# A change to a kernel

A Trainium2 kernel in raw Bass. Each change is traced through the code before it is run; then its result is given, and at the end why.

## The inputs

From the reference program:

~~~python
D_MODEL = 1024
BATCH = 1
SEQ = 256
DEPTH = 1
MIX_WIDTH = D_MODEL
CONV_WIDTH = MIX_WIDTH // 2
FFT_WIDTH = MIX_WIDTH - CONV_WIDTH
GROUP_DIM = 64
CONV_HEADS = CONV_WIDTH // GROUP_DIM
FFT_GROUPS = FFT_WIDTH // GROUP_DIM
IN_PROJ_WIDTH = 3 * CONV_WIDTH + FFT_WIDTH
CONV_K = 3
MEM_LEN = 256
XATTN_HEADS = 4
XATTN_HEAD_DIM = D_MODEL // XATTN_HEADS
N_EXPERTS = 32
TOP_K = 4
D_EXPERT = D_MODEL
SWIGLU_LIMIT = 7.0
SWIGLU_ALPHA = 1.702
ROW_BLOCK = 128
EPS = 1e-5
DEPTH_2 = 4
N_MIXERS = 3
ROPE_THETA = 500000.0
EPS_2 = 1e-6
Q_BLOCK = 128
MASK_VALUE = -1e30
A_HEADS = 8
A_HEAD_DIM = D_MODEL // A_HEADS // 2
A_V_DIM = 2 * A_HEAD_DIM
A_ROT = A_HEAD_DIM // 4
B_HEADS = 16
B_Q_RANK = 384
B_KV_RANK = 256
B_NOPE = 64
B_ROPE = 32
B_V = 64
C_GROUPS = ((128, 1), (512, 4), (2048, 16))
C_HEADS = 16
C_HEAD_DIM = 64
C_ROT = C_HEAD_DIM // 4
C_BLOCK = 64
FFN_DIM = -(-8 * D_MODEL // (3 * 256)) * 256
N_A = (DEPTH_2 + 2) // 3
N_B = (DEPTH_2 + 1) // 3
N_C = DEPTH_2 // 3
def setup_inputs(seed=0):
    out = dict(first_inputs(seed))
    for name, value in second_inputs(seed + 1).items():
        if name != "x":
            out[name + "_2"] = value
    return out
def setup_inputs(seed=0):
    import zlib
    import numpy as np
    out = dict(_drawn_inputs(seed))
    spreads = {}
    factors = {'norm_xattn': 8.0,
     'b_gate_up': 3.304,
     'b_down': 2.682,
     'final_norm_2': 2.829,
     'a_lambda_q2_2': 3.265,
     'a_subln_2': 3.262,
     'b_q_norm_2': 8.0,
     'b_kv_norm_2': 8.0}
    for name, (base, spread) in spreads.items():
        noise = np.random.default_rng([zlib.crc32(name.encode()), seed]).standard_normal(out[name].shape)
        drawn = base * np.exp(spread * noise) if base else spread * noise
        out[name] = jnp.asarray(drawn.astype(out[name].dtype))
    for name, factor in factors.items():
        out[name] = (out[name] * factor).astype(out[name].dtype)
    return out
~~~

## The kernel

This version passes the check below. Parts that the changes do not touch are left out, as marked.

~~~python
import math
import numpy as np
import concourse.bass as bass
from concourse import mybir
from contextlib import ExitStack
F32 = mybir.dt.float32
F32R = mybir.dt.float32r
I32 = mybir.dt.int32
ALU = mybir.AluOpType
ACT = mybir.ActivationFunctionType
AX = mybir.AxisListType
D = 1024
S = 256
P = 128
KB = D // P
NT = S // P
HALF = D // 2
CB = HALF // P
# ... lines 19 to 32 stand in the diff
    cols = []
    def put(name, a):
        a = np.asarray(a, np.float64).reshape(P, -1)
        CONST[name] = (sum(c.shape[1] for c in cols), a.shape[1])
        cols.append(a)
# ... lines 38 to 46 stand in the diff
    put("cs_b", rope_table(32, 0, 16))
    q, k = np.arange(S)[:, None], np.arange(S)[None, :]
    near = np.abs(q - k) <= 64
# ... lines 50 to 78 left out
CONSTS = const_table()
# ... lines 80 to 92 left out
N_PRE = 28
# ... lines 94 to 104 left out
N_POST = _at
def program(nc, x, mem, consts, dft, params, pre, post, router, bgu, bdown, wgu, wdn, out):
    ctx = ExitStack()
    with ctx:
        def sb(name, shape, dt=F32):
            return ctx.enter_context(nc.sbuf_tensor(name, shape, dt))
# ... lines 111 to 116 stand in the diff
        hid_lo = sb("hid_lo", [P, 4, S], F32R)
        w_hi = sb("w_hi", [P, SR, UW], F32R)
        w_lo = sb("w_lo", [P, SR, UW], F32R)
        ring = sb("ring", [P, R, UW])
        con = sb("con", [P, CONSTS.shape[1]])
        par = sb("par", [P, NPARAM])
        big_at = -(-nc.sbuf_base // 32) * 32
        big = sb("big", [P, 9 * 2048])
# ... lines 125 to 127 left out
        root = sb("root", [P, S])
        rstd = sb("rstd", [P, S])
        eps1 = sb("eps1", [P, 1])
# ... lines 131 to 136 stand in the diff
            return con[:, a:a + n]
        def g(name, k=0):
            return par[:, PARAM[name] + k:PARAM[name] + k + 1]
        def blocks(a, w=S):
            return a.rearrange("p (b n) -> p b n", n=w)
        def f32(a):
            return a.bitcast(F32)
        def area(at, n):
            return big[:, at * 256:(at + n) * 256]
        ones, ident = c("ones"), c("ident")
        s_x, s_mem, s_const = sem("x_loaded"), sem("mem_loaded"), sem("const_loaded")
# ... lines 148 to 156 stand in the diff
        s_osp = sem("att_out_rounded")
        s_evac = sem("tile_evacuated")
        s_xadd = sem("residual_added")
        s_sq, s_sum, s_root, s_rstd, s_norm = (sem(n) for n in ("norm_squared", "norm_summed", "norm_root", "norm_rstd", "norm_ready"))
        s_link = sem("dve_step")
        s_raw, s_rot = sem("rope_raw"), sem("rope_rotated")
        s_fpq, s_fpe, s_fy = sem("fft_seq_done"), sem("fft_seq_copied"), sem("fft_group_done")
        s_sc, s_max, s_exp, s_prob, s_tr, s_pt, s_pv, s_o = (sem("att_" + n) for n in ("scores", "max", "exp", "prob", "turned", "probt", "pv", "out"))
        s_sig = sem("ffn_sigmoid")
        s_out = sem("out_written")
# ... lines 167 to 174 left out
        POST_PH = Phase(post_in, post_hi, post_lo, post_done, N_POST)
# ... lines 176 to 180 left out
        def split_act(act, ph, u, i=0, per=0):
# ... lines 182 to 188 left out
        def split_dve(dve, ph, u, i=0, per=0):
# ... lines 190 to 194 left out
        def wait_unit(pe, ph, u, i=0, per=0):
            pe.wait_ge(ph.lo, u + 1 + i * per)
        def products(pe, out, w, x, k0, k1, start, stop, **kw):
            for k in range(k0, k1):
                (wh, wl), (xh, xl) = w(k), x(k)
                pe.matmul(out, wh, xh, start=start and k == k0, stop=False, **kw)
                pe.matmul(out, wh, xl, start=False, stop=False, **kw)
                mm = pe.matmul(out, wl, xh, start=False, stop=stop and k == k1 - 1, **kw)
            return mm
# ... lines 204 to 214 left out
        def norm_ready(eng, j, k=None):
# ... lines 216 to 268 left out
        link = Link()
# ... lines 270 to 280 left out
        def project(pe, ph, u, t, kind, src, kc=KB, i=0, per=0, tper=None):
# ... lines 282 to 285 left out
            for h in range(2):
                if kind == "T":
                    mm = products(pe, o[:, h * S:(h + 1) * S], lambda k: (wh[:, k, h * P:(h + 1) * P], wl[:, k, h * P:(h + 1) * P]), lambda k: src[k], 0, kc, True, True)
                else:
                    mm = products(pe, o[:, h * S:(h + 1) * S], lambda k: (src[k][0][:, h * P:(h + 1) * P], src[k][1][:, h * P:(h + 1) * P]), lambda k: (wh[:, k, :], wl[:, k, :]), 0, kc, True, True)
            mm.then_inc(ph.done, 1)
        def tile_done(eng, ph, u, i=0, per=0):
# ... lines 293 to 316 left out
            STAGES.append(dict(pe=pe, act=act, dve=dve, sp=sp))
        def loads(ph, dram, u0, n, width=UW):
            def run(sp):
# ... lines 320 to 327 stand in the diff
            def run(act):
                for u in range(u0, u0 + n):
                    split_act(act, ph, u + SR)
            return run
        def copy_stage(name, ph, dram, u0, kinds, src, src_ready, dests, kc=KB):
# ... lines 333 to 373 left out
        def attention(name, heads, groups, twins, q, k, v, pv_parts, o_dst, scale, ready, masks=None, coef=None, o_free=None):
# ... lines 375 to 385 left out
            W = groups * S
# ... lines 387 to 410 left out
            def turn(pe, h):
                pe.wait_ge(s_prob, base["prob"] + h + 1)
                if groups > 1 and h >= 1:
                    pe.wait_ge(s_pt, base["pt"] + h)
                if groups == 1 and h >= 2:
                    pe.wait_ge(s_pt, base["pt"] + h - 1)
                for ch in range(W // P):
                    for t in range(NT):
                        mm = pe.transpose(tbank(h, ch // 2)[:, (ch % 2) * S + t * P:(ch % 2) * S + (t + 1) * P],
                                          pr(h)[:, t, ch * P:(ch + 1) * P], ident)
                mm.then_inc(s_tr, 1)
# ... lines 422 to 494 left out
            def turned(act, h):
                act.wait_ge(s_tr, base["tr"] + h + 1)
                if h >= 1:
                    act.wait_ge(s_pv, base["pv"] + h)
                for j in range(groups):
                    ins = act.activation(probt[:, j * 512:(j + 1) * 512], tbank(h, j)[:, :], ACT.Copy)
                ins.then_inc(s_pt, 1)
# ... lines 502 to 539 left out
        def rope_stage(name, ph, dram, u0, spec, src, src_ready, rot, tabs, kc=KB, times=1, step=0):
# ... lines 541 to 771 left out
        def first_splits(ph, sp=None):
# ... lines 773 to 819 left out
        n_conv = norm_stage("conv", yc, (his[0:4], los[0:4]), ("g_conv", 0), HALF, eps1, lambda eng, k: eng.wait_ge(s_conv, 1), lambda dve: dve.wait_ge(pre_done, 16))
        n_fft = norm_stage("fft", yf, (his[4:8], los[4:8]), ("g_fft", 0), HALF, eps1, lambda eng, k: eng.wait_ge(s_fpe, CB + k + 1), none)
# ... lines 822 to 824 left out
        o_n = attention("xattn", 4, 1, 1,
# ... lines 826 to 828 left out
                        lambda n: (ht[:, 2 * n:2 * n + 2, :], hl[:, 2 * n:2 * n + 2, :]), 256 ** -0.5, lambda pe: pe.wait_ge(s_evac, t_q))
        t = resid_stage("w_o", PRE_PH, pre, PRE["w_o"], hts, lambda pe, o_n=o_n: pe.wait_ge(s_o, o_n))
# ... lines 831 to 929 stand in the diff
                for q_ in range(2):
                    for k in range(4):
                        mm = pe.transpose(bank[4 + 2 * t_ + q_][:, k * P:(k + 1) * P], hm[:, 4 * q_ + k, t_ * P:(t_ + 1) * P], ident)
                    mm.then_inc(s_ht, 1)
            pe.wait_ge(s_mc, 48)
            rw = rtr_s[:, :].rearrange("p (k n) -> p k n", n=E)
            for t_ in range(NT):
                for k in range(KB):
                    mm = pe.matmul(bank[1][:, t_ * E:(t_ + 1) * E], hm[:, k, t_ * P:(t_ + 1) * P], rw[:, k, :], start=(k == 0), stop=(k == KB - 1))
            mm.then_inc(s_lg, 1)
            pe.wait_ge(s_gt, 1)
# ... lines 941 to 1019 stand in the diff
                act.activation(h2[:, q_ // 2, (q_ % 2) * 512:(q_ % 2 + 1) * 512], bank[4 + q_][:, :], ACT.Copy).then_inc(s_h2, 1)
            act.wait_ge(s_lm, 1)
            for t_ in range(NT):
# ... lines 1023 to 1082 stand in the diff
            for t_ in range(NT):
                ins = dve.max(top8[:, t_, :], logit[:, t_, :])
            link(ins, dve)
            for t_ in range(NT):
                dve.tensor_scalar(st_[:, 4 + t_:5 + t_], top8[:, t_, 0:1], -1.0, None, ALU.mult).then_inc(s_lm, 1) if t_ else \
# ... lines 1088 to 1090 left out
            for t_ in range(NT):
                ins = dve.tensor_scalar(more[:, t_, :], logit[:, t_, :], top8[:, t_, TOP - 1:TOP], None, ALU.is_gt)
# ... lines 1093 to 1097 left out
            ins = dve.tensor_scalar(st_[:, 0:2], st_[:, 0:2], -1.0, float(TOP), ALU.mult, ALU.add)
            link(ins, dve)
            cur = 0
            for sh in (1, 2, 4, 8, 16):
                link(dve.tensor_tensor(eqs[1 - cur][:, :, 16:48], eqs[cur][:, :, 16:48], eqs[cur][:, :, 16 - sh:48 - sh], ALU.add), dve)
                cur = 1 - cur
            for t_ in range(NT):
# ... lines 1105 to 1110 stand in the diff
            link(dve.tensor_reduce(st_[:, 8:10], gates, AX.X, ALU.add), dve)
            link(dve.reciprocal(st_[:, 10:12], st_[:, 8:10]), dve)
            for t_ in range(NT):
                ins = dve.tensor_scalar(gates[:, t_, :], gates[:, t_, :], st_[:, 10 + t_:11 + t_], None, ALU.mult)
            link(ins, dve)
            dve.memset(over[:, 60:61], 0.0).then_inc(s_gt, 1)
            dve.wait_ge(s_ps, 1)
# ... lines 1118 to 1212 stand in the diff
        n_fin = norm_stage("first_final", xts, xts, ("norm_final", 0), D, eps1, moe_stage, none)
        src_wait = lambda eng, k: norm_ready(eng, n_fin, k)
        sl = dict(sq=sem("subln_squared"), sm=sem("subln_summed"), rt=sem("subln_root"), rd=sem("subln_ready"), nm=sem("subln_scaled"), hi=sem("subln_rounded"))
        sl_n = [0]
        for l in range(4):
            n_a = norm_stage(f"attn{l}", xts, (his, los), ("attn", 8 * l), D, eps2, src_wait, none)
            a_ready = lambda pe, n_a=n_a: norm_ready(pe, n_a)
            if l in (0, 3):
# ... lines 1221 to 1240 left out
                def sub_pe(pe, k=sl_n[0], o_n=o_n):
                    pe.wait_ge(s_o, o_n)
                    for h in range(8):
                        pe.wait_ge(sl["sq"], 8 * k + h + 1)
                        mm = pe.matmul(bank[h // 2][:, (h % 2) * S:(h % 2 + 1) * S], ones, sq[:, h, :], start=True, stop=True)
# ... lines 1246 to 1308 left out
        stage(sp=last_sp)
# ... lines 1310 to 1332 left out
def lay_out(inputs):
# ... lines 1334 to 1349 left out
    def gate_up(w, f):
        return w.reshape(KB, P, 2, f // P, P).transpose(3, 1, 0, 2, 4).reshape(f // P, P, UW)
    def rows(w):
        return w.reshape(-1, 2, P, D).transpose(0, 2, 1, 3).reshape(-1, P, UW)
# ... lines 1354 to 1374 left out
    params = np.concatenate([
        col(a["norm_mix"][0]), col(a["norm_mem"][0]), col(a["norm_xattn"][0]), col(a["norm_ffn"][0]), col(a["norm_final"]),
        col(a["g_conv_out"][0]), col(a["g_fft_out"][0]), col(a["conv_w"][0].reshape(-1)), col(a["attn_norm_2"].reshape(-1)),
        col(a["ffn_norm_2"].reshape(-1)), col(a["final_norm_2"]), col(a["b_q_norm_2"].reshape(-1)), col(a["b_kv_norm_2"].reshape(-1)),
        col(a["a_subln_2"].reshape(-1)), rep(np.concatenate([a["b_router"][0]] * 2)), rep(lam)], 1)
    return {
# ... lines 1381 to 1389 stand in the diff
    import concourse.bacc as bacc
    from concourse.bass_utils import run_bass_kernel_spmd
# ... lines 1392 to 1400 left out
~~~

## The check

Each version is built for the chip and then run in the instruction-level simulator with its race detector on. The run must end, and the outputs must be finite and agree with the reference within bounds. A version can fail by a data race, a semaphore race, a deadlock, NaN or inf, wrong values, a read of memory that it has not written, or a refusal by the build. The simulator fills memory that was never written with NaN and refuses most reads of bytes that still belong to an earlier tile.

## Change 1, to the kernel above

~~~diff
--- before.py
+++ after.py
@@ -19,14 +19,16 @@
 GROUP = 64
 E = 32
 TOP = 4
-CAP = P
-ITEMS = E + 8
+CAP = 64
+LEVELS = S // CAP
+ITEMS = E + 16
 FB = 22
 EPS1, EPS2 = 1e-5, 1e-6
 LIMIT, ALPHA = 7.0, 1.702
 R = 4
 SR = 2
 UW = 2048
+MSLOTS = 12
 MASKED = -1e30
 CONST = {}
 def const_table():
@@ -38,9 +40,10 @@
     put("ones", np.ones((P, P)))
     put("ident", np.eye(P))
     put("before", np.triu(np.ones((P, P)), 1))
-    put("slot", np.tile(np.arange(2 * P), (P, 1)))
-    put("expert", np.arange(P)[:, None])
-    put("mod32", np.arange(P)[:, None] % E == np.arange(E)[None, :])
+    put("slot", np.tile(np.arange(CAP), (P, 2)))
+    put("code", (E + np.arange(P))[:, None])
+    put("expert", (np.arange(P) % E)[:, None])
+    put("limit", (CAP * (1 + np.arange(P) // E))[:, None])
     put("rot_ac", rotation(64, 0, 8))
     put("cs_ac", rope_table(64, 0, 8))
     put("rot_b", rotation(32, 0, 16))
@@ -111,6 +114,7 @@
         def sem(name):
             return ctx.enter_context(nc.semaphore(name))
         xt = sb("xt", [P, KB, S])
+        ht_at = -(-nc.sbuf_base // 32) * 32
         ht = sb("ht_hi", [P, KB, S], F32R)
         hl = sb("ht_lo", [P, KB, S], F32R)
         hid_hi = sb("hid_hi", [P, 4, S], F32R)
@@ -131,6 +135,7 @@
         eps2 = sb("eps2", [P, 1])
         small = sb("small", [P, 64])
         items = sb("items", [1, 1 + 2 * ITEMS], I32)
+        UNIT = UW * 4
         bank = [ctx.enter_context(nc.psum_tensor(f"bank{b}", [P, 512], F32)) for b in range(8)]
         def c(name):
             a, n = CONST[name]
@@ -148,9 +153,8 @@
         s_eps = sem("eps_set")
         pre_in = [sem(f"pre_in{i}") for i in range(R)]
         pre_done, pre_hi, pre_lo = sem("pre_unit_done"), sem("pre_unit_rounded"), sem("pre_unit_split")
-        moe_in = [sem(f"moe_in{i}") for i in range(R)]
-        moe_done = sem("moe_unit_done")
-        moe_over = sem("moe_over")
+        moe_in = [sem(f"moe_in{i}") for i in range(MSLOTS)]
+        moe_used = sem("moe_unit_used")
         post_in = [sem(f"post_in{i}") for i in range(R)]
         post_done, post_hi, post_lo = sem("post_unit_done"), sem("post_unit_rounded"), sem("post_unit_split")
         s_nhi, s_nlo = sem("norm_rounded"), sem("norm_split")
@@ -320,8 +324,6 @@
                 for u in range(u0, u0 + n):
                     if u >= R:
                         sp.wait_ge(ph.lo, u - R + 1)
-                    elif ph is POST_PH and u == 0:
-                        sp.wait_ge(moe_over, 1)
                     sp.dma_start(ring[:, u % R, 0:width], dram[u, :, 0:width]).then_inc(ph.arrived[u % R], 16)
             return run
         def splits_act(ph, u0, n):
@@ -831,99 +833,71 @@
         n_ffn = norm_stage("moe", xts, [area(56 + k, 1) for k in range(KB)], ("norm_ffn", 0), D, eps1, after_tiles(t), none)
         hm = area(56, 8).rearrange("p (k n) -> p k n", n=S)
         h2 = area(0, 8).rearrange("p (t n) -> p t n", t=NT)
-        sel = area(12, 1).rearrange("p (t n) -> p t n", t=NT)
-        selw = area(13, 1).rearrange("p (t n) -> p t n", t=NT)
-        selt = area(14, 1)
-        act_rows = area(16, 4)
-        ys = area(24, 4)
-        cut = area(28, 1).rearrange("p (a n) -> p a n", a=2)
-        u1 = area(29, 1).rearrange("p (a n) -> p a n", a=2)
-        sg = area(30, 1).rearrange("p (a n) -> p a n", a=2)
-        gs = area(31, 1).rearrange("p (a n) -> p a n", a=2)
-        def parts(a, b0, n, w):
-            return a[:, b0:b0 + n, :].rearrange("p k n -> p (k n)").rearrange("p (k n) -> p k n", n=w)
-        xg_hi, xg_lo = parts(ht, 0, 4, CAP), parts(hl, 0, 4, CAP)
-        mh_hi, mh_lo = parts(hid_hi, 0, 4, CAP), parts(hid_lo, 0, 4, CAP)
-        bias_t = parts(ht, 4, 4, 2 * CAP)
-        pick = parts(hl, 4, 1, CAP)[:, 0, :]
-        gt = area(32, 1)
+        gu_s = [area(16 + b, 1) for b in range(2)]
+        hid = area(18, 2).rearrange("p (k n) -> p k n", n=CAP)
+        xg = area(20, 2).rearrange("p (k n) -> p k n", n=CAP)
+        ys = area(22, 2)
+        selt = area(24, 1)
+        sel = area(25, 1)[:, 0:NT * CAP].rearrange("p (t n) -> p t n", t=NT)
+        selw = area(26, 1).rearrange("p (t n) -> p t n", t=NT)
+        g_s, u_s, sg, gs = (area(27 + k, 1).rearrange("p (b n) -> p b n", b=2) for k in range(4))
+        gt = area(31, 1)
+        POS, GATE = 32 * 256, 33 * 256
+        pos_l, gate_l = (big[:, at:at + 256].rearrange("p (t l n) -> p t l n", t=NT, l=LEVELS) for at in (POS, GATE))
+        own_bias = big[:, 34 * 256:34 * 256 + 2 * KB]
+        over = big[:, 35 * 256:35 * 256 + 64]
+        tab = big[:, 35 * 256 + 64:35 * 256 + 65]
+        BGU = 37 * 256
+        bgu_s = big[:, BGU:BGU + E * 2 * KB]
+        rtr_s = area(39, 1)
+        bdn_s = area(52, 4)[0:E, :]
         def rt(k, w=64):
             return big[:, 40 * 256 + k * 64:40 * 256 + k * 64 + w].rearrange("p (t n) -> p t n", t=NT)
         logit, gates, more, equal, chosen, posm, tmp = (rt(k) for k in range(7))
+        NC = (LEVELS - 1) * E
+        chosen_l = big[:, 44 * 256:44 * 256 + NT * NC].rearrange("p (t l n) -> p t l n", t=NT, l=LEVELS - 1)
         top8 = big[:, 47 * 256:47 * 256 + 16].rearrange("p (t n) -> p t n", t=NT)
         st_ = big[:, 47 * 256 + 16:47 * 256 + 32]
         eqs = [big[:, 48 * 256 + k * 96:48 * 256 + k * 96 + 96].rearrange("p (t n) -> p t n", t=NT) for k in range(2)]
-        lim, alim, tab = (big[:, 50 * 256 + 56 + k:50 * 256 + 57 + k] for k in range(3))
-        over = big[:, 50 * 256:50 * 256 + 64]
-        bgu_s = area(51, 4)
-        bdn_s = area(64, 4)[0:E, :]
-        rtr_s = area(55, 1)
+        slots = [ring[:, r, :] for r in range(R)]
+        slots += [nc.alloc_sbuf_tensor_at(f"moe_w{k}", [P, UW], F32, offset=ht_at + UNIT * at)[:, :] for k, at in enumerate((3, 5, 4, 6, 0, 1, 2))]
+        slots += [area(8, 8)]
         fours = [sem(n) for n in ("moe_const", "turned_tokens", "tokens_copied", "logits", "logit_max", "logit_exp", "gate_step", "positions", "item_list", "items_ready")]
         s_mc, s_ht, s_h2, s_lg, s_lm, s_le, s_gt, s_ps, s_il, s_items = fours
-        (m_sel, m_gath, m_xhi, m_xlo, m_tsel, m_selt, m_tab, m_u1, m_cut, m_sig, m_a, m_th, m_hhi, m_hlo, m_ys, m_scat, m_add, m_gs, s_bhi, s_blo) = (
-            sem("moe_" + n) for n in ("selected", "gathered", "rows_rounded", "rows_split", "selection_turned", "selection_copied",
-                                      "table_loaded", "up_clamped", "gate_cut", "sigmoid", "activated", "hidden_turned", "hidden_rounded", "hidden_split",
-                                      "result_copied", "scattered", "added", "gate_times_sigmoid", "bias_rounded", "bias_split"))
-        moe_hi, moe_lo, moe_first = sem("moe_half_rounded"), sem("moe_half_split"), sem("moe_first_half_done")
-        s_gtp, s_gtc, s_bd = sem("gates_turned"), sem("gates_copied"), sem("down_bias_done")
+        (m_sel, m_gath, m_xg, m_bias, m_gue, m_th, m_g, m_u, m_sig, m_gs, m_h, m_ys, m_tsel, m_selt, m_scat, m_add, m_tab) = (
+            sem("moe_" + n) for n in ("selected", "gathered", "rows_copied", "own_bias", "gate_up_copied", "gate_up_turned", "gate_cut", "up_cut",
+                                      "sigmoid", "gate_times_sigmoid", "hidden", "result_copied", "selection_turned", "selection_copied",
+                                      "scattered", "added", "table_loaded"))
+        s_gtp, s_gtc, s_bd, s_bda = sem("gates_turned"), sem("gates_copied"), sem("down_bias_done"), sem("down_bias_added")
         s_big = sem("residual_after_moe")
-        PER = 12
-        HW = UW // 2
-        FREE = 2 * (R - 1)
-        MSR = SR + 1
-        more_hi, more_lo = ([nc.alloc_sbuf_tensor_at(f"{name}{f}", [P, HW], F32R, offset=big_at + 1024 * at)[:, :] for f, at in enumerate(ats)]
-                            for name, ats in (("more_hi", (8, 20)), ("more_lo", (33, 68))))
-        def half(a, l, f):
-            return a[:, l, f * HW:(f + 1) * HW]
-        def half_hi(l, f):
-            return half(w_hi, l % MSR, f) if l % MSR < SR else more_hi[f]
-        def half_lo(l, f):
-            return half(w_lo, l % MSR, f) if l % MSR < SR else more_lo[f]
-        def used_half(eng, l, f, i):
-            if l >= MSR:
-                eng.wait_ge(moe_done if f else moe_first, l - MSR + 1 + i * PER)
-        def round_half(act, l, f, i=0):
-            if f == 0:
-                act.wait_ge(moe_in[l % R], 16 * (l // R + 1) + i * (16 * PER // R))
-            used_half(act, l, f, i)
-            act.activation(half_hi(l, f), half(ring, l % R, f), ACT.Copy).then_inc(moe_hi, 1)
-        def rest_half(dve, l, f, i=0):
-            dve.wait_ge(moe_hi, 2 * l + f + 1 + i * 2 * PER)
-            dve.tensor_tensor(half_lo(l, f), half(ring, l % R, f), f32(half_hi(l, f)), ALU.subtract).then_inc(moe_lo, 1)
-        def gate_up(j):
-            return bank[(4, 5, 2, 3)[j % 4]]
-        def turned(j, n):
-            at = (j // 4 * 2 + j % 2) * P
-            return bank[6 + j // 2 % 2][:, at:at + n * P]
-        def weights(l, f, at, n):
-            return half_hi(l, f)[:, at:at + n], half_lo(l, f)[:, at:at + n]
-        def wait_half(pe, l, f, i=0):
-            pe.wait_ge(moe_lo, FREE + 2 * l + f + 1 + i * 2 * PER)
+        PER = MSLOTS
+        def free_at_start(sp, l):
+            if l < R:
+                sp.wait_ge(pre_lo, N_PRE - R + 1 + (l - N_PRE % R) % R)
+            elif l in (4, 5):
+                sp.wait_ge(pre_done, N_PRE - 1)
+            elif l < 10:
+                sp.wait_ge(pre_done, N_PRE)
         def moe_sp(sp):
-            sp.wait_ge(pre_done, N_PRE)
-            sp.dma_start(bgu_s[:, :], bgu).then_inc(s_mc, 16)
-            sp.dma_start(bdn_s[:, :], bdown).then_inc(s_mc, 16)
+            sp.wait_ge(pre_done, N_PRE - 4)
+            sp.dma_start(bgu_s, bgu).then_inc(s_mc, 16)
             sp.dma_start(rtr_s[:, :], router).then_inc(s_mc, 16)
-            def load(l, i, e):
-                src = wgu[e, l] if l < KB else wdn[e, l - KB]
-                sp.dma_start(ring[:, l % R, :], src).then_inc(moe_in[l % R], 16)
-            for l in range(PER):
-                if l < R:
-                    sp.wait_ge(pre_lo, N_PRE - R + 1 + (l - N_PRE % R) % R)
-                else:
-                    sp.wait_ge(moe_lo, FREE + 2 * (l - R + 1))
-                load(l, 0, 0)
+            for l in (10, 11, 0, 1, 2, 3, 4, 5, 6, 7, 8, 9):
+                if l == 4:
+                    sp.wait_ge(pre_done, N_PRE - 1)
+                    sp.dma_start(bdn_s[:, :], bdown).then_inc(s_mc, 16)
+                free_at_start(sp, l)
+                src = wgu[0, l] if l < KB else wdn[0, l - KB]
+                sp.dma_start(slots[l], src).then_inc(moe_in[l], 16)
             sp.wait_ge(s_items, 1)
             n = sp.value_load(items[0:1, 0:1], min_val=E, max_val=ITEMS - 1)
             with sp.Fori(1, n) as i:
-                e = sp.value_load(items[0:1, bass.ds(i + 1, 1)], min_val=0, max_val=E - 1)
+                e = sp.value_load(items[0:1, bass.ds(i + 1 + ITEMS, 1)], min_val=0, max_val=E - 1)
                 for l in range(PER):
-                    sp.wait_ge(moe_lo, FREE + 2 * (l - R + 1) + i * 2 * PER)
+                    sp.wait_ge(moe_used, i * PER + l + 1 - PER)
                     src = wgu[bass.ds(e, 1), l] if l < KB else wdn[bass.ds(e, 1), l - KB]
-                    sp.dma_start(ring[:, l % R, :], src.rearrange("a p n -> (a p) n")).then_inc(moe_in[l % R], 16)
-            for l in range(MSR):
-                sp.wait_ge(moe_lo, FREE + 2 * (l - R + 1) + n * 2 * PER)
-                load(l, 0, 0)
+                    sp.dma_start(slots[l], src.rearrange("a p n -> (a p) n")).then_inc(moe_in[l], 16)
+            sp.wait_ge(moe_used, n * PER + R - PER)
         def moe_pe(pe):
             norm_ready(pe, n_ffn)
             for t_ in range(NT):
@@ -941,79 +915,88 @@
             pe.matmul(bank[2][:, 0:E], c("before"), chosen[:, 0, :], start=True, stop=True)
             pe.matmul(bank[2][:, E:2 * E], ones, chosen[:, 0, :], start=True, stop=False)
             pe.matmul(bank[2][:, E:2 * E], c("before"), chosen[:, 1, :], start=False, stop=True)
-            pe.matmul(bank[3][0:E, 0:2], chosen[:, 0, :], ones[:, 0:2], start=True, stop=False)
-            pe.matmul(bank[3][0:E, 0:2], chosen[:, 1, :], ones[:, 0:2], start=False, stop=True).then_inc(s_ps, 1)
+            for t_ in range(NT):
+                mm = pe.matmul(bank[3][0:NC, 0:2], chosen_l[:, t_, :, :].rearrange("p l n -> p (l n)"), ones[:, 0:2], start=(t_ == 0), stop=(t_ == 1))
+            mm.then_inc(s_ps, 1)
             pe.wait_ge(s_il, 1)
-            pe.matmul(bank[1][0:E, 0:2], c("before")[0:E, 0:E], over[0:E, 0:2], start=True, stop=True).then_inc(s_ps, 1)
+            pe.matmul(bank[1][0:NC, 0:2], c("before")[0:NC, 0:NC], over[0:NC, 0:2], start=True, stop=True).then_inc(s_ps, 1)
             pe.wait_ge(s_il, 2)
-            pe.matmul(bank[3][0:1, 0:8], c("expert")[0:E, 0:1], over[0:E, 8:16], start=True, stop=True)
-            pe.matmul(bank[1][0:1, 0:2], over[0:E, 0:1], ones[0:E, 0:2], start=True, stop=True).then_inc(s_ps, 1)
+            pe.matmul(bank[3][0:1, 0:16], c("code")[0:NC, 0:1], over[0:NC, 8:24], start=True, stop=True)
+            pe.matmul(bank[3][0:1, 16:32], c("expert")[0:NC, 0:1], over[0:NC, 8:24], start=True, stop=True)
+            pe.matmul(bank[1][0:1, 0:2], over[0:NC, 0:1], ones[0:NC, 0:2], start=True, stop=True).then_inc(s_ps, 1)
             pe.wait_ge(s_gt, 2)
             for t_ in range(NT):
                 mm = pe.transpose(bank[2][0:E, t_ * P:(t_ + 1) * P], gates[:, t_, :], ident)
             mm.then_inc(s_gtp, 1)
             pe.wait_ge(s_gtc, 1)
+            pe.wait_ge(s_h2, 4)
+            for d in range(KB):
+                mm = pe.matmul(bank[4 + d // 2][:, (d % 2) * S:(d % 2 + 1) * S], bdn_s[:, d * P:(d + 1) * P], gt[0:E, :], start=True, stop=True)
+            mm.then_inc(s_bd, 1)
+            pe.wait_ge(s_bda, 4)
             pe.wait_ge(s_items, 1)
-            pe.wait_ge(s_h2, 4)
             n = pe.value_load(items[0:1, 0:1], min_val=E, max_val=ITEMS - 1)
-            pe.wait_ge(s_blo, 1)
             def gather(value):
                 pe.wait_ge(m_sel, value)
                 for d in range(KB):
                     for t_ in range(NT):
-                        mm = pe.matmul(bank[2 + d // 4][:, (d % 4) * CAP:(d % 4 + 1) * CAP], h2[:, t_, d * P:(d + 1) * P], sel[:, t_, :], start=(t_ == 0), stop=(t_ == 1))
+                        mm = pe.matmul(bank[6][:, d * CAP:(d + 1) * CAP], h2[:, t_, d * P:(d + 1) * P], sel[:, t_, :], start=(t_ == 0), stop=(t_ == 1))
                 mm.then_inc(m_gath, 1)
-            def turn_hidden(j, i):
-                pe.wait_ge(m_a, j + 1 + i * KB)
-                if j == 2:
-                    pe.wait_ge(m_selt, i + 1)
-                if j >= 4:
-                    pe.wait_ge(m_hlo, j // 2 - 1 + i * 4)
-                mm = pe.transpose(turned(j, 1), act_rows[:, j * P:(j + 1) * P], ident)
-                if j % 2:
-                    mm.then_inc(m_th, 1)
+            def gate_up(f, i):
+                pe.wait_ge(m_gue, 4 * i + f + 1)
+                for u in (2 * f, 2 * f + 1):
+                    pe.wait_ge(moe_in[u], 16 * i + 16)
+                    w = slots[u].rearrange("p (k g n) -> p k g n", k=4, g=2)
+                    for k4 in range(4):
+                        k = 4 * (u % 2) + k4
+                        for half in range(2):
+                            mm = pe.matmul(bank[2 + f % 2][CAP * half:CAP * half + CAP, 0:S], xg[:, k, :], w[:, k4, half, :], start=(k == 0), stop=(k == KB - 1))
+                    mm.then_inc(moe_used, 1)
+            def turn(f, i):
+                pe.wait_ge(m_gue, 4 * i + f + 3)
+                pe.wait_ge(m_u, 4 * i + f + 1)
+                for c_ in range(2):
+                    mm = pe.transpose(bank[4 + f % 2][:, c_ * P:(c_ + 1) * P], gu_s[f % 2][:, c_ * P:(c_ + 1) * P], ident)
+                mm.then_inc(m_th, 1)
+            def down(m, i):
+                u = KB + m
+                pe.wait_ge(m_h, 4 * i + m + 1)
+                pe.wait_ge(moe_in[u], 16 * i + 16)
+                w = slots[u].rearrange("p (k h n) -> p k h n", k=2, h=2)
+                for k2 in range(2):
+                    for half in range(2):
+                        mm = pe.matmul(bank[7][CAP * half:CAP * half + CAP, :], hid[:, 2 * m + k2, :], w[:, k2, half, :], start=(m == 0 and k2 == 0), stop=(m == 3 and k2 == 1))
+                mm.then_inc(moe_used, 1)
             gather(1)
             with pe.Fori(0, n) as i:
+                pe.wait_ge(m_xg, i + 1)
+                gate_up(0, i)
+                pe.wait_ge(m_add, 4 * i + 4)
                 for t_ in range(NT):
-                    mm = pe.transpose(bank[7][:, t_ * P:(t_ + 1) * P], selw[:, t_, :], ident)
+                    mm = pe.transpose(bank[0][:, t_ * P:(t_ + 1) * P], selw[:, t_, :], ident)
                 mm.then_inc(m_tsel, 1)
-                pe.wait_ge(m_xlo, 2 + i * 2)
-                for j in range(KB):
-                    if j < 2:
-                        pe.wait_ge(m_add, j + 1 + i * 4)
-                    elif j >= 4:
-                        pe.wait_ge(m_gs, j - 3 + i * KB)
-                    o = gate_up(j)[:, 0:2 * CAP]
-                    r0 = 2 * E * (j // 4)
-                    pe.matmul(o, pick[r0:r0 + 2 * E, :], bias_t[r0:r0 + 2 * E, j % 4, :], start=True, stop=False)
-                    for f in range(2):
-                        wait_half(pe, j, f, i)
-                        mm = products(pe, o, lambda k: (xg_hi[:, k, :], xg_lo[:, k, :]), lambda k: weights(j, f, (k - f * (KB // 2)) * 256, 256), f * (KB // 2), (f + 1) * (KB // 2), False, f == 1)
-                        mm.then_inc(moe_done if f else moe_first, 1)
-                    if j >= 3:
-                        turn_hidden(j - 3, i)
-                pe.wait_ge(m_add, 4 + i * 4)
-                for m in range(4):
-                    pe.wait_ge(m_hlo, m + 1 + i * 4)
-                    for k2 in range(2):
-                        k = 2 * m + k2
-                        wait_half(pe, KB + m, k2, i)
-                        for hf in range(2):
-                            mm = products(pe, bank[hf][:, :], lambda k_: (mh_hi[:, k, :], mh_lo[:, k, :]), lambda k_: weights(KB + m, k2, hf * 512, 512),
-                                          k, k + 1, k == 0, k == KB - 1)
-                        mm.then_inc(moe_done if k2 else moe_first, 1)
-                    for j in ((5,), (6, 7), (), ())[m]:
-                        turn_hidden(j, i)
+                gate_up(1, i)
+                turn(0, i)
+                gate_up(2, i)
+                turn(1, i)
+                gate_up(3, i)
+                turn(2, i)
+                pe.wait_ge(m_ys, i + 1)
+                down(0, i)
+                turn(3, i)
+                for m in range(1, 4):
+                    down(m, i)
                 gather(i + 2)
-                pe.wait_ge(m_ys, i + 1)
-                for d in range(KB):
-                    mm = pe.matmul(bank[(4, 5, 0, 1)[d // 2]][:, (d % 2) * S:(d % 2 + 1) * S], ys[:, d * P:(d + 1) * P], selt, start=True, stop=True)
-                    if d % 2:
-                        mm.then_inc(m_scat, 1)
-            pe.wait_ge(s_bd, 1)
-            for d in range(KB):
-                mm = pe.matmul(bank[(2, 3, 6, 7)[d // 2]][:, (d % 2) * S:(d % 2 + 1) * S], bdn_s[:, d * P:(d + 1) * P], gt[0:E, :], start=True, stop=True)
-            mm.then_inc(moe_over, 1)
+                pe.wait_ge(m_selt, i + 1)
+                pe.wait_ge(m_u, 4 * i + 6)
+                pe.wait_ge(m_ys, i + 2)
+                for q_ in range(4):
+                    for half in range(2):
+                        d = 4 * half + q_
+                        mm = pe.matmul(bank[(0, 1, 4, 5)[2 * (q_ // 2) + half]][:, (q_ % 2) * S:(q_ % 2 + 1) * S], ys[CAP * half:CAP * half + CAP, q_ * P:(q_ + 1) * P],
+                                       selt[CAP * half:CAP * half + CAP, :], start=True, stop=True)
+                        if q_ % 2:
+                            mm.then_inc(m_scat, 1)
         def moe_act(act):
             for q_ in range(4):
                 act.wait_ge(s_ht, q_ + 1)
@@ -1023,60 +1006,46 @@
                 act.activation(gates[:, t_, :], logit[:, t_, :], ACT.Exp, bias=st_[:, 4 + t_:5 + t_]).then_inc(s_le, 1)
             act.wait_ge(s_gtp, 1)
             act.activation(gt[0:E, :], bank[2][0:E, 0:S], ACT.Copy).then_inc(s_gtc, 1)
-            act.wait_ge(s_mc, 48)
-            act.activation(bias_t, bgu_s.rearrange("p (k n) -> p k n", n=2 * CAP), ACT.Copy).then_inc(s_bhi, 1)
-            for l in range(MSR):
-                for f in range(2):
-                    round_half(act, l, f)
-            def rows_round(i):
+            def rows(i):
                 act.wait_ge(m_gath, i + 1)
-                for b_ in range(2):
-                    act.activation(xg_hi[:, 4 * b_:4 * b_ + 4, :], bank[2 + b_][:, :].rearrange("p (a n) -> p a n", n=CAP), ACT.Copy).then_inc(m_xhi, 1)
-            def sigmoid(j, i):
-                if j >= 2:
-                    act.wait_ge(m_gs, j - 1 + i * KB)
-                act.wait_ge(m_u1, j + 1 + i * KB)
-                act.activation(cut[:, j % 2, :], gate_up(j)[:, 0:CAP], ACT.Relu, bias=lim, scale=-1.0).then_inc(m_cut, 1)
-                act.wait_ge(m_cut, j + 1 + i * KB)
-                act.activation(sg[:, j % 2, :], cut[:, j % 2, :], ACT.Sigmoid, bias=alim, scale=-ALPHA).then_inc(m_sig, 1)
-            def hidden_round(p, i):
-                act.wait_ge(m_th, p + 1 + i * 4)
-                if p >= 2:
-                    act.wait_ge(m_hlo, p - 1 + i * 4)
-                act.activation(mh_hi[:, 2 * p:2 * p + 2, :], turned(2 * p, 2).rearrange("p (a n) -> p a n", a=2), ACT.Copy).then_inc(m_hhi, 1)
-            rows_round(0)
+                act.activation(xg[:, :, :], bank[6][:, :].rearrange("p (k n) -> p k n", n=CAP), ACT.Copy).then_inc(m_xg, 1)
+            def copied(f, i):
+                act.wait_ge(moe_used, i * PER + 2 * f + 2)
+                act.wait_ge(m_th, 4 * i + f + 1)
+                act.activation(gu_s[f % 2], bank[2 + f % 2][:, 0:S], ACT.Copy).then_inc(m_gue, 1)
+            def sigmoid(f, i):
+                act.wait_ge(m_g, 4 * i + f + 1)
+                act.wait_ge(m_gs, 4 * i + f + 1)
+                act.activation(sg[:, f % 2, :], g_s[:, f % 2, :], ACT.Sigmoid, scale=ALPHA).then_inc(m_sig, 1)
+            rows(0)
             act.wait_ge(s_items, 1)
             n = act.value_load(items[0:1, 0:1], min_val=E, max_val=ITEMS - 1)
             with act.Fori(0, n) as i:
                 act.activation(tab, eps1[:, 0:1], ACT.Sigmoid).then_inc(m_tab, 1)
                 act.wait_ge(m_tab, i + 1)
+                copied(0, i)
                 act.wait_ge(m_tsel, i + 1)
-                act.activation(selt, bank[7][:, 0:S], ACT.Copy).then_inc(m_selt, 1)
-                for j in range(KB):
-                    for f in range(2):
-                        if j < KB - 1:
-                            round_half(act, j + MSR, f, i)
-                    if j:
-                        sigmoid(j - 1, i)
-                    if j % 2 and j >= 5:
-                        hidden_round(j // 2 - 2, i)
-                sigmoid(KB - 1, i)
-                for l in range(KB - 1, PER - 1):
-                    if l < KB + 1:
-                        hidden_round(l - KB + 3, i)
-                    for f in range(2):
-                        round_half(act, l + MSR, f, i)
-                round_half(act, PER - 1 + MSR, 0, i)
-                act.wait_ge(moe_done, PER + i * PER)
-                act.activation(ys[:, 0:512], bank[0][:, :], ACT.Copy)
-                act.activation(ys[:, 512:1024], bank[1][:, :], ACT.Copy).then_inc(m_ys, 1)
-                round_half(act, PER - 1 + MSR, 1, i)
-                rows_round(i + 1)
+                act.wait_ge(m_scat, 4 * i + 4)
+                act.activation(selt, bank[0][:, 0:S], ACT.Copy).then_inc(m_selt, 1)
+                copied(1, i)
+                sigmoid(0, i)
+                copied(2, i)
+                sigmoid(1, i)
+                copied(3, i)
+                sigmoid(2, i)
+                sigmoid(3, i)
+                act.wait_ge(moe_used, i * PER + PER)
+                act.activation(ys, bank[7][:, :], ACT.Copy).then_inc(m_ys, 1)
+                rows(i + 1)
+            act.wait_ge(moe_used, n * PER)
         def moe_dve(dve):
-            dve.sem_inc(moe_lo, FREE)
-            dve.wait_ge(s_mc, 48)
-            dve.memset(lim, LIMIT)
-            dve.memset(alim, ALPHA * LIMIT)
+            dve.sem_inc(m_gue, 2)
+            dve.sem_inc(m_u, 2)
+            dve.sem_inc(m_th, 2)
+            dve.sem_inc(m_gs, 2)
+            dve.sem_inc(m_ys, 1)
+            dve.sem_inc(m_add, 4)
+            dve.sem_inc(m_scat, 4)
             dve.wait_ge(s_lg, 1)
             br = par[:, PARAM["b_router"]:PARAM["b_router"] + 64].rearrange("p (t n) -> p t n", t=NT)
             link(dve.tensor_tensor(logit, bank[1][:, 0:64].rearrange("p (t n) -> p t n", t=NT), br, ALU.add), dve)
@@ -1105,6 +1074,8 @@
                 ins = dve.scalar_tensor_tensor(tmp[:, t_, :], eqs[cur][:, t_, 16:48], st_[:, t_:t_ + 1], equal[:, t_, :], ALU.is_le, ALU.mult)
             link(ins, dve)
             link(dve.tensor_tensor(chosen, tmp, more, ALU.add), dve)
+            for l in range(LEVELS - 1):
+                dve.tensor_copy(chosen_l[:, :, l, :], chosen)
             dve.memset(over[:, 60:61], 0.0).then_inc(s_gt, 1)
             dve.wait_ge(s_le, 2)
             link(dve.tensor_tensor(gates, gates, chosen, ALU.mult), dve)
@@ -1118,95 +1089,71 @@
             link(dve.tensor_scalar(tmp, bank[2][:, 0:64].rearrange("p (t n) -> p t n", t=NT), 1.0, None, ALU.add), dve)
             link(dve.tensor_tensor(tmp, tmp, chosen, ALU.mult), dve)
             link(dve.tensor_scalar(posm, tmp, -1.0, None, ALU.add), dve)
-            dve.tensor_scalar(over[0:E, 0:2], bank[3][0:E, 0:2], float(CAP), None, ALU.is_gt).then_inc(s_il, 1)
+            for l in range(LEVELS):
+                dve.tensor_scalar(pos_l[:, :, l, :], posm, -float(CAP * l), None, ALU.add)
+                dve.tensor_copy(gate_l[:, :, l, :], gates)
+            dve.tensor_scalar(over[0:NC, 0:2], bank[3][0:NC, 0:2], c("limit")[0:NC, 0:1], None, ALU.is_gt).then_inc(s_il, 1)
             dve.wait_ge(s_ps, 2)
-            link(dve.tensor_copy(over[0:E, 4:5], bank[1][0:E, 0:1]), dve)
-            dve.tensor_scalar(over[0:E, 8:16], c("slot")[0:E, 0:8], over[0:E, 4:5], over[0:E, 0:1], ALU.is_equal, ALU.mult).then_inc(s_il, 1)
+            link(dve.tensor_copy(over[0:NC, 4:5], bank[1][0:NC, 0:1]), dve)
+            dve.tensor_scalar(over[0:NC, 8:24], c("slot")[0:NC, 0:16], over[0:NC, 4:5], over[0:NC, 0:1], ALU.is_equal, ALU.mult).then_inc(s_il, 1)
             dve.wait_ge(s_ps, 3)
             dve.tensor_scalar(items[0:1, 0:1], bank[1][0:1, 0:1], float(E), None, ALU.add)
             dve.tensor_copy(items[0:1, 1:1 + E], c("slot")[0:1, 0:E])
-            dve.tensor_copy(items[0:1, 1 + E:1 + ITEMS], bank[3][0:1, 0:8])
-            dve.memset(items[0:1, 1 + ITEMS:1 + ITEMS + E], 0)
-            link(dve.memset(items[0:1, 1 + ITEMS + E:1 + 2 * ITEMS], CAP), dve)
+            dve.tensor_copy(items[0:1, 1 + E:1 + ITEMS], bank[3][0:1, 0:16])
+            dve.tensor_copy(items[0:1, 1 + ITEMS:1 + ITEMS + E], c("slot")[0:1, 0:E])
+            link(dve.tensor_copy(items[0:1, 1 + ITEMS + E:1 + 2 * ITEMS], bank[3][0:1, 16:32]), dve)
             dve.memset(over[:, 60:61], 0.0).then_inc(s_items, 1)
-            dve.sem_inc(m_add, 4)
-            dve.wait_ge(s_bhi, 1)
-            for r0 in (E, 3 * E):
-                o = bias_t[r0:r0 + E]
-                ins = dve.tensor_tensor(o, bgu_s[r0:r0 + E].rearrange("p (k n) -> p k n", n=2 * CAP), f32(o), ALU.subtract)
-            ins.then_inc(s_blo, 1)
-            for l in range(MSR):
-                for f in range(2):
-                    rest_half(dve, l, f)
+            dve.wait_ge(s_mc, 48)
+            up_bias = bgu_s.rearrange("p (e g n) -> p e g n", e=E, g=2)[:, :, 1, :]
+            link(dve.tensor_scalar(up_bias, up_bias, 1.0, None, ALU.add), dve)
             dve.wait_ge(s_items, 1)
             n = dve.value_load(items[0:1, 0:1], min_val=E, max_val=ITEMS - 1)
             def select(i, first=False):
-                if first:
-                    e, r0 = 0, 0
-                else:
-                    e = dve.value_load(items[0:1, bass.ds(i + 1, 1)], min_val=0, max_val=E - 1)
-                    r0 = dve.value_load(items[0:1, bass.ds(i + 1 + ITEMS, 1)], min_val=0, max_val=CAP)
+                code = 0 if first else dve.value_load(items[0:1, bass.ds(i + 1, 1)], min_val=0, max_val=LEVELS * E - 1)
                 for t_ in range(NT):
-                    pc = posm[:, t_, 0:1] if first else big[:, bass.ds(40 * 256 + 5 * 64 + t_ * 32 + e, 1)]
-                    gc = gates[:, t_, 0:1] if first else big[:, bass.ds(40 * 256 + 64 + t_ * 32 + e, 1)]
-                    rows = c("slot")[:, 0:CAP] if first else con[:, bass.ds(CONST["slot"][0] + r0, CAP)]
-                    dve.tensor_scalar(sel[:, t_, :], rows, pc, None, ALU.is_equal)
-                    dve.tensor_scalar(selw[:, t_, :], rows, pc, gc, ALU.is_equal, ALU.mult)
-                mc = c("mod32")[:, 0:1] if first else con[:, bass.ds(CONST["mod32"][0] + e, 1)]
-                dve.tensor_scalar(pick, ones, mc, None, ALU.mult).then_inc(m_sel, 1)
+                    pc = big[:, POS + t_ * P:POS + t_ * P + 1] if first else big[:, bass.ds(POS + t_ * P + code, 1)]
+                    gc = big[:, GATE + t_ * P:GATE + t_ * P + 1] if first else big[:, bass.ds(GATE + t_ * P + code, 1)]
+                    dve.tensor_scalar(sel[:, t_, :], c("slot")[:, 0:CAP], pc, None, ALU.is_equal)
+                    ins = dve.tensor_scalar(selw[:, t_, :], c("slot"), pc, gc, ALU.is_equal, ALU.mult)
+                ins.then_inc(m_sel, 1)
             select(0, True)
-            def rows_rest(i):
-                for b_ in range(2):
-                    dve.wait_ge(m_xhi, 1 + b_ + i * 2)
-                    o = xg_hi[:, 4 * b_:4 * b_ + 4, :]
-                    dve.tensor_tensor(xg_lo[:, 4 * b_:4 * b_ + 4, :], bank[2 + b_][:, :].rearrange("p (a n) -> p a n", n=CAP), f32(o), ALU.subtract).then_inc(m_xlo, 1)
-            def hidden_rest(p, i):
-                dve.wait_ge(m_hhi, p + 1 + i * 4)
-                dve.tensor_tensor(mh_lo[:, 2 * p:2 * p + 2, :], turned(2 * p, 2).rearrange("p (a n) -> p a n", a=2), f32(mh_hi[:, 2 * p:2 * p + 2, :]), ALU.subtract).then_inc(m_hlo, 1)
-            def activate(j, i):
-                dve.wait_ge(m_gs, j + 1 + i * KB)
-                dve.scalar_tensor_tensor(act_rows[:, j * P:(j + 1) * P], u1[:, j % 2, :], 1.0, gs[:, j % 2, :], ALU.add, ALU.mult).then_inc(m_a, 1)
-            def gate_times_sigmoid(j, i):
-                dve.wait_ge(m_sig, j + 1 + i * KB)
-                dve.scalar_tensor_tensor(gs[:, j % 2, :], gate_up(j)[:, 0:CAP], LIMIT, sg[:, j % 2, :], ALU.min, ALU.mult).then_inc(m_gs, 1)
-            rows_rest(0)
-            with dve.Fori(0, n) as i:
-                for j in range(KB):
-                    if j < KB - 1:
-                        rest_half(dve, j + MSR, 0, i)
-                    if j >= 2:
-                        activate(j - 2, i)
-                    if j >= 6:
-                        hidden_rest(j - 6, i)
-                    if j < KB - 1:
-                        rest_half(dve, j + MSR, 1, i)
-                    if j:
-                        gate_times_sigmoid(j - 1, i)
-                    if j >= 2:
-                        dve.wait_ge(m_a, j - 1 + i * KB)
-                    dve.wait_ge(moe_done, j + 1 + i * PER)
-                    dve.tensor_scalar(u1[:, j % 2, :], gate_up(j)[:, CAP:2 * CAP], LIMIT, -LIMIT, ALU.min, ALU.max).then_inc(m_u1, 1)
-                activate(KB - 2, i)
-                gate_times_sigmoid(KB - 1, i)
-                activate(KB - 1, i)
-                for l in range(KB - 1, PER):
-                    if l < KB + 1:
-                        hidden_rest(l - KB + 3, i)
-                    for f in range(2):
-                        rest_half(dve, l + MSR, f, i)
-                    if l == KB:
-                        dve.wait_ge(m_tsel, i + 1)
-                        select(i + 1)
-                rows_rest(i + 1)
-                for b_ in range(4):
-                    dve.wait_ge(m_scat, b_ + 1 + i * 4)
-                    o = xt[:, 2 * b_:2 * b_ + 2, :]
-                    dve.tensor_tensor(o, o, bank[(4, 5, 0, 1)[b_]][:, :].rearrange("p (a n) -> p a n", a=2), ALU.add).then_inc(m_add, 1)
-            dve.memset(over[:, 60:61], 0.0).then_inc(s_bd, 1)
-            dve.wait_ge(moe_over, 1)
+            dve.wait_ge(s_bd, 1)
             for b_ in range(4):
                 o = xt[:, 2 * b_:2 * b_ + 2, :]
-                dve.tensor_tensor(o, o, bank[(2, 3, 6, 7)[b_]][:, :].rearrange("p (a n) -> p a n", a=2), ALU.add).then_inc(s_big, 1)
+                dve.tensor_tensor(o, o, bank[4 + b_][:, :].rearrange("p (a n) -> p a n", a=2), ALU.add).then_inc(s_bda, 1)
+            def activate(f, i):
+                dve.wait_ge(m_th, 4 * i + f + 3)
+                for c_ in range(2):
+                    ins = dve.tensor_scalar(g_s[:, f % 2, c_ * CAP:(c_ + 1) * CAP], bank[4 + f % 2][:, c_ * P:c_ * P + CAP], own_bias[:, 2 * f + c_:2 * f + c_ + 1], LIMIT, ALU.add, ALU.min)
+                ins.then_inc(m_g, 1)
+                for c_ in range(2):
+                    ins = dve.tensor_scalar(u_s[:, f % 2, c_ * CAP:(c_ + 1) * CAP], bank[4 + f % 2][:, c_ * P + CAP:(c_ + 1) * P], own_bias[:, KB + 2 * f + c_:KB + 2 * f + c_ + 1],
+                                            LIMIT + 1.0, ALU.add, ALU.min)
+                ins.then_inc(m_u, 1)
+                dve.wait_ge(m_sig, 4 * i + f + 1)
+                dve.tensor_tensor(gs[:, f % 2, :], g_s[:, f % 2, :], sg[:, f % 2, :], ALU.mult).then_inc(m_gs, 1)
+                dve.wait_ge(m_u, 4 * i + f + 3)
+                dve.wait_ge(m_gs, 4 * i + f + 3)
+                dve.wait_ge(m_ys, i + 1)
+                dve.scalar_tensor_tensor(hid[:, 2 * f:2 * f + 2, :].rearrange("p k n -> p (k n)"), u_s[:, f % 2, :], 1.0 - LIMIT, gs[:, f % 2, :], ALU.max, ALU.mult).then_inc(m_h, 1)
+            with dve.Fori(0, n) as i:
+                e = dve.value_load(items[0:1, bass.ds(i + 1 + ITEMS, 1)], min_val=0, max_val=E - 1)
+                dve.tensor_copy(own_bias, big[:, bass.ds(BGU + e * (2 * KB), 2 * KB)]).then_inc(m_bias, 1)
+                dve.wait_ge(m_bias, i + 1)
+                activate(0, i)
+                activate(1, i)
+                dve.wait_ge(m_gath, i + 1)
+                dve.wait_ge(m_tsel, i + 1)
+                select(i + 1)
+                activate(2, i)
+                activate(3, i)
+                for b_ in range(4):
+                    dve.wait_ge(m_scat, 4 * i + b_ + 5)
+                    p_ = (0, 2, 1, 3)[b_]
+                    o = xt[:, 2 * p_:2 * p_ + 2, :]
+                    dve.tensor_tensor(o, o, bank[(0, 1, 4, 5)[b_]][:, :].rearrange("p (a n) -> p a n", a=2), ALU.add).then_inc(m_add, 1)
+            dve.wait_ge(m_add, 4 * n + 4)
+            dve.memset(over[:, 60:61], 0.0).then_inc(s_big, 1)
         stage(pe=moe_pe, act=moe_act, dve=moe_dve, sp=moe_sp)
         moe_stage = lambda eng, k: eng.wait_ge(s_big, k // 2 + 1)
         first_splits(POST_PH)
@@ -1381,9 +1328,9 @@
         "xin": channels(a["x"][0]), "memin": channels(a["mem"][0]), "consts": CONSTS, "dft": DFT, "params": params,
         "pre": np.stack(pre), "post": np.stack(post),
         "router": a["w_router"][0].reshape(KB, P, E).transpose(1, 0, 2).reshape(P, -1),
-        "bgu": a["b_gate_up"][0].reshape(E, 2, 2, 4, P).transpose(2, 0, 3, 1, 4).reshape(2, 1, E, D).repeat(2, 1).reshape(P, D),
+        "bgu": a["b_gate_up"][0].reshape(E, 2, KB, P).transpose(3, 0, 1, 2).reshape(P, E * 2 * KB),
         "bdown": a["b_down"][0],
-        "wgu": a["w_gate_up"][0].reshape(E, KB, P, 2, KB, P).transpose(0, 4, 2, 1, 3, 5).reshape(E, KB, P, UW),
+        "wgu": a["w_gate_up"][0].reshape(E, 2, 4, P, 2, 4, 2 * P).transpose(0, 5, 1, 3, 2, 4, 6).reshape(E, KB, P, UW),
         "wdn": a["w_down"][0].reshape(E, 4, 2, P, D).transpose(0, 1, 3, 2, 4).reshape(E, 4, P, UW),
     }
 def kernel(**inputs):
~~~

### Trace

1. Hunks in order.
- Constants: CAP goes from 128 to 64, LEVELS=4, ITEMS=48, MSLOTS=12. "slot", "code", "expert" and "limit" are rebuilt and "mod32" goes.
- `ht_at` and `UNIT` (8192 bytes) are added.
- Semaphores: `moe_in` becomes 12 semaphores, `moe_used` replaces `moe_done`, and `moe_over` goes.
- `loads` loses the POST wait on `moe_over`.
- The areas are re-laid, and slots are ring 0..3, seven aliases over ht..w_lo, and area(8,8).
- moe_sp, moe_pe, moe_act and moe_dve are rewritten. The split products go, and the down bias moves ahead of the item loop.
- The end of moe_dve now has one `then_inc(s_big, 1)`. `moe_stage` stays as a context line.
- Host layouts of bgu and wgu change.

2. Do the aliased slots match their waits? From `ht_at`, in units of 8192 bytes: ht is 0, hl is 1, the two hid tensors (4 KiB each) are 2, w_hi (SR=2) is 3 and 4, w_lo is 5 and 6. Slots 4..10 take 3,5,4,6,0,1,2. Slots 4 and 5 are half 0 of w_hi and w_lo, last used by pre unit 26. `pre_done >= 27` covers it. Slots 6..9 wait for 28, which covers unit 27 and the ht/hl sources. Slots 10 and 11 load after only `sp.wait_ge(pre_done, N_PRE - 4)`, as do bgu (37, 38) and the router (39). Whether attention still uses hid, area 8..15 or 37..39 then is decided by lines left out, so that stays open.

3. Does slot reuse in the item loop hold? SP at item i waits `moe_used >= i*PER + l + 1 - PER`. For i=1, l=0 this is 1, met by the first unit's increment of item 0. For i=1, l=11 it is 12. PE increments in the order units 0..7, then 8..11, so the count names the right unit. PE's `moe_in[u] >= 16*i+16` has one semaphore per slot, so two loads never share a count in flight. After the loop SP waits `n*PER + R - PER`, which is unit 3 of the last item: all four ring slots are free for POST loads. The removed `moe_over` wait is replaced here.

4. Can the primed semaphores stick? DVE adds m_gue 2, m_u 2, m_th 2, m_gs 2, m_ys 1, m_add 4, m_scat 4.
- Item 0: gate_up(0) needs m_gue 1 and gate_up(1) needs 2. ACT copied(0) needs moe_used 2 and m_th 1, giving m_gue 3. turn(0) needs m_gue 3 and m_u 1, giving m_th 3. activate(0) needs m_th 3.
- gate_up(2) needs m_gue 3. copied(2) needs m_th 3. turn(2) needs m_gue 5 and m_u 3, which activate(0) gives.
- DVE then waits m_gath 1 and m_tsel 1, both issued earlier on PE, and select(1) gives m_sel 2 for gather(2).
- down(0) needs m_ys 1 and m_h 1. Scatter needs m_u 6, which is 2+4. m_scat goes to 8, and DVE waits 5..8, giving m_add 8, which item 1 needs as 4*1+4.
A middle trip shifts each count by 4 or 12 alike. In the last trip gather(n+1) needs m_sel n+1, given by select(n). The loop itself finishes.

5. Do PSUM banks meet? gate_up writes 2 and 3, turn 4 and 5, gather 6, down 7, selection 0, scatter 0, 1, 4, 5. The two scatter halves use rows 0..63 and 64..127, so different row tiles. The PSUM page of the Trainium skill says different row tiles must not write one bank at once. `(0, 1, 4, 5)[2 * (q_ // 2) + half]` keeps half 0 in 0 and 4, half 1 in 1 and 5. Bank 0 is rewritten by the turned selection only after m_add, and by scatter only after m_selt. Disjoint.

6. Do two halves in one bank clear each other's bits? gate_up's start flags go to partitions 0..63 and 64..127, separate quadrants, and the zero region is bank × quadrants by that page. The same holds in bank 7.

7. Is the arithmetic right? A wgu unit is 2f+khalf with columns k4, g, n, matching `"p (k g n) -> p k g n"`. After the turn, columns 0..63 are gate and 64..127 up. Biases 2f+c_ and KB+2f+c_ match bgu's p,e,g,k order. The up bias has 1 added, then min 8 and max -6 give clip(up)+1. Scatter's p_ = (0,2,1,3) maps bank 1 to d 4,5 and bank 4 to d 2,3, as written. NC=96, code 32+r gives expert r%32 at level 1+r//32, and limit 64, 128, 192 agrees. No disagreement.

8. Do item reads stay inside? select(n) reads index n+1, at most 48, within 97 columns; all 96 entries are written before s_items. Dynamic reads of big at POS + t_*P + code stay within 256 columns.

9. Is s_big still enough? Before, DVE incremented it four times in `for b_ in range(4)`. Now those four increments go to `s_bda`, and s_big gets only `dve.memset(over[:, 60:61], 0.0).then_inc(s_big, 1)`, outside any loop. Its total is 1. The reader is unchanged: `eng.wait_ge(s_big, k // 2 + 1)`. For k=0 and k=1 it needs 1, for k=2 it needs 2, for k=7 it needs 4.

10. Is k ever 2 or more? `norm_stage("first_final", xts, xts, ..., D, eps1, moe_stage, none)` has width D, eight blocks. norm_stage's body is left out, but the same argument for the fft norm is `eng.wait_ge(s_fpe, CB + k + 1)` over four blocks, which makes k a per-block index. Nothing printed raises s_big again. So the first engine reading residual block 2 waits for a value that is never reached. Every later stage depends on this norm, so the kernel cannot end.

11. Weighing. The s_big shortfall is met on every schedule, once the item loop has ended. The early loads of step 2 could be a race sooner, but only if unseen lines place live data there. The rest closed. The forecast is a hang in the first_final norm.

Verdict before the run: it deadlocks (chance of passing: 4 in 100).

### Result

The version deadlocked.

~~~text
DeadlockException: Deadlock detected!
simulate(): machine quiescent with 36 timeline(s) still parked — deadlock:
  core 0 I-11949: parked on SemWait { wait: SyncWait { sync_type: semaphore, id: 192, ant_name: Some("residual_after_moe"), wait_mode: sem_ge_imm, wait_value: Some(2), wait_reg: None }, receive_overhead_ns: 8 }
  core 0 I-14479: parked on SemWait { wait: SyncWait { sync_type: semaphore, id: 138, ant_name: Some("norm_root"), wait_mode: sem_ge_imm, wait_value: Some(7), wait_reg: None }, receive_overhead_ns: 7 }
  core 0 I-17223: parked on SemWait { wait: SyncWait { sync_type: semaphore, id: 96, ant_name: Some("barrier_Pool_Activation_PE_DVE_SP_gather"), wait_mode: sem_ge_imm, wait_value: Some(4), wait_reg: None }, receive_overhead_ns: 8 }
  core 0 I-285: parked on SemWait { wait: SyncWait { sync_type: semaphore, id: 130, ant_name: Some("post_unit_split"), wait_mode: sem_ge_imm, wait_value: Some(3), wait_reg: None }, receive_overhead_ns: 0 }
[cut]
~~~

## Why change 1 failed

Another version passed the same check. Against the failing version:

~~~diff
--- before.py
+++ after.py
@@ -894,10 +894,10 @@
             with sp.Fori(1, n) as i:
                 e = sp.value_load(items[0:1, bass.ds(i + 1 + ITEMS, 1)], min_val=0, max_val=E - 1)
                 for l in range(PER):
-                    sp.wait_ge(moe_used, i * PER + l + 1 - PER)
+                    sp.wait_ge(moe_used, i * PER + l + 1)
                     src = wgu[bass.ds(e, 1), l] if l < KB else wdn[bass.ds(e, 1), l - KB]
                     sp.dma_start(slots[l], src.rearrange("a p n -> (a p) n")).then_inc(moe_in[l], 16)
-            sp.wait_ge(moe_used, n * PER + R - PER)
+            sp.wait_ge(moe_used, n * PER + R)
         def moe_pe(pe):
             norm_ready(pe, n_ffn)
             for t_ in range(NT):
@@ -1010,7 +1010,7 @@
                 act.wait_ge(m_gath, i + 1)
                 act.activation(xg[:, :, :], bank[6][:, :].rearrange("p (k n) -> p k n", n=CAP), ACT.Copy).then_inc(m_xg, 1)
             def copied(f, i):
-                act.wait_ge(moe_used, i * PER + 2 * f + 2)
+                act.wait_ge(moe_used, i * PER + PER + 2 * f + 2)
                 act.wait_ge(m_th, 4 * i + f + 1)
                 act.activation(gu_s[f % 2], bank[2 + f % 2][:, 0:S], ACT.Copy).then_inc(m_gue, 1)
             def sigmoid(f, i):
@@ -1034,11 +1034,12 @@
                 copied(3, i)
                 sigmoid(2, i)
                 sigmoid(3, i)
-                act.wait_ge(moe_used, i * PER + PER)
+                act.wait_ge(moe_used, i * PER + 2 * PER)
                 act.activation(ys, bank[7][:, :], ACT.Copy).then_inc(m_ys, 1)
                 rows(i + 1)
-            act.wait_ge(moe_used, n * PER)
+            act.wait_ge(moe_used, n * PER + PER)
         def moe_dve(dve):
+            dve.sem_inc(moe_used, PER)
             dve.sem_inc(m_gue, 2)
             dve.sem_inc(m_u, 2)
             dve.sem_inc(m_th, 2)
@@ -1155,7 +1156,7 @@
             dve.wait_ge(m_add, 4 * n + 4)
             dve.memset(over[:, 60:61], 0.0).then_inc(s_big, 1)
         stage(pe=moe_pe, act=moe_act, dve=moe_dve, sp=moe_sp)
-        moe_stage = lambda eng, k: eng.wait_ge(s_big, k // 2 + 1)
+        moe_stage = lambda eng, k: eng.wait_ge(s_big, 1)
         first_splits(POST_PH)
         n_fin = norm_stage("first_final", xts, xts, ("norm_final", 0), D, eps1, moe_stage, none)
         src_wait = lambda eng, k: norm_ready(eng, n_fin, k)
~~~

The message's first line parks on `residual_after_moe`, the semaphore `s_big`, waiting for 2. The change moved the four `then_inc(s_big, 1)` of the closing `for b_ in range(4)` loop to `s_bda`. It left `s_big` one increment, `dve.memset(over[:, 60:61], 0.0).then_inc(s_big, 1)`, after the item loop, so its total is 1.

The reader `moe_stage = lambda eng, k: eng.wait_ge(s_big, k // 2 + 1)` was not changed. For `first_final` it asks 1 at k=0 and 1, then 2 at k=2, which nothing printed can reach. The norm stops there; the parks on `norm_root`, `post_unit_split` and the barrier likely follow from it.

In the earlier kernel the same lambda was safe because four increments, one per pair of blocks, stood behind it.

The repair's `eng.wait_ge(s_big, 1)` cures this. The single increment follows `dve.wait_ge(m_add, 4 * n + 4)`, so all four residual adds of the last item are complete when it fires. The other three hunks raise `moe_used` and the waits on it by `PER`, 12 each, and do not touch this wait.

The deciding rule comes from the code: a wait for 2 on a count that ends at 1 never returns. The Trainium skill's page on hangs lists unsatisfiable semaphore waits as a cause of hangs, so a chip would hang too (not run).

The trace in hindsight. The forecast was right. Step 9 decided it: "Its total is 1" against a need of 2 at k=2, the value in the message.

Step 4 has one false sentence: "A middle trip shifts each count by 4 or 12 alike". `m_sel`, `m_gath`, `m_tsel` and `m_ys` move by 1 per item, and `moe_in` by 16. Its conclusion holds: a park at 2 likely means the waits for 1 had passed, so the item loop had ended.

Step 10 inferred the per-block k from a left-out `norm_stage` body; the wait value 2 bears it out. Step 2 rested partly on left-out lines. Its open doubt about early loads stands unchanged in the passing version, where the simulator reports no race; a chip run is not settled by that.

To carry over. When a change merges several increments of a semaphore into one, or moves them to another semaphore, recount its final total against every remaining wait, including an untouched lambda whose wait value grows with a block index.
